# A change to a kernel

A Trainium2 kernel in raw Bass. Each change is traced through the code before it is run; then its result is given, and at the end why.

## The inputs

From the reference program:

~~~python
D_MODEL = 1024
BATCH = 1
SEQ = 512
DEPTH = 2
CHUNK = 64
MIX_WIDTH = D_MODEL
ATT_HEADS = 8
ATT_HEAD_DIM = 64
ATT_WIDTH = ATT_HEADS * ATT_HEAD_DIM
LEFT_CHUNKS = 8
BAND = (LEFT_CHUNKS + 1) * CHUNK
REL_CLIP = 256
RET_HEADS = 4
RET_HEAD_DIM = 128
RET_WIDTH = RET_HEADS * RET_HEAD_DIM
SPLIT_WIDTHS = (ATT_WIDTH, ATT_WIDTH, ATT_WIDTH, ATT_WIDTH,
                RET_WIDTH, RET_WIDTH, RET_WIDTH, RET_WIDTH)
IN_WIDTH = sum(SPLIT_WIDTHS)
EPS = 1e-6
ROPE_BASE = 10000.0
NEG_INF = -1e30
N_A = DEPTH // 2
N_B = DEPTH - N_A
N_HEADS = 16
HEAD_DIM = D_MODEL // N_HEADS
D_FF = 2816
CONV_WIDTH = 31
Q_BLOCK = 128
RMS_EPS = 1e-6
LN_EPS = 1e-5
HALF_STEP = 0.5
_drawn_inputs = setup_inputs
def setup_inputs(seed=0):
    out = dict(first_inputs(seed))
    for name, value in second_inputs(seed + 1).items():
        if name != "x":
            out[name + "_2"] = value
    return out
def setup_inputs(seed=0):
    import zlib
    import numpy as np
    out = dict(_drawn_inputs(seed))
    spreads = {}
    factors = {'rel_bias': 6.923,
     'ffn1_norm_2': 4.979,
     'mix_norm_2': 4.387,
     'ffn2_norm_2': 5.97,
     'conv_b_pw1_2': 26.036,
     'conv_b_dw_2': 20.044,
     'conv_ln_g_2': 16.39,
     'conv_ln_b_2': 32.674,
     'conv_b_pw2_2': 22.935,
     'kv_norm_2': 17.345,
     'final_norm_2': 8.742}
    for name, (base, spread) in spreads.items():
        noise = np.random.default_rng([zlib.crc32(name.encode()), seed]).standard_normal(out[name].shape)
        drawn = base * np.exp(spread * noise) if base else spread * noise
        out[name] = __import__('jax').numpy.asarray(drawn.astype(out[name].dtype))
    for name, factor in factors.items():
        out[name] = (out[name] * factor).astype(out[name].dtype)
    return out
~~~

## The kernel

This version passes the check below. Parts that the changes do not touch are left out, as marked.

~~~python
import math
import numpy as np
import concourse.bass as bass
from concourse import mybir
P = 128
DEPTH = 2
D_MODEL = 1024
SEQ = 512
KD = D_MODEL // P
ST = SEQ // P
ATT_HEADS, ATT_DIM = 8, 64
ATT_PAIRS = ATT_HEADS // 2
BAND_CHUNK = 64
REL_CLIP = 256
RET_HEADS, RET_DIM = 4, 128
SB_HEADS, SB_DIM = 16, 64
SB_PAIRS = SB_HEADS // 2
D_FF = 2816
KF = D_FF // P
# ... lines 20 to 26 stand in the diff
MASK = 2.0 ** 100
ROPE_BASE = 10000.0
CHUNK = 16 * P
DOWN_CHUNK = KF_HALF * P
VECS = [
    ("norm0", KD), ("norm1", KD), ("final_gain", KD),
    ("ffn1_norm0", KD), ("ffn1_norm1", KD), ("mix_norm0", KD), ("mix_norm1", KD),
# ... lines 34 to 39 stand in the diff
    VCOL[_name] = N_VECS
    N_VECS += _n
class Tally:
    def __init__(self, sem):
        self.sem, self.count, self.offset = sem, 0, 0
    def inc(self, instruction, by=1):
        instruction.then_inc(self.sem, by)
        self.count += by
    def now(self):
        return self.count + self.offset
class Loop:
    def __init__(self, eng, start, end, per):
        self.eng, self.start, self.end, self.per = eng, start, end, per
    def __enter__(self):
        self.before = {t: t.count for t in self.per}
        self.fori = self.eng.Fori(self.start, self.end)
        i = self.fori.__enter__()
        for t, m in self.per.items():
            t.offset = (i - self.start) * m
        return i
    def __exit__(self, *error):
        if error[0] is None:
            for t, m in self.per.items():
                assert t.count - self.before[t] == m, (t.count - self.before[t], m)
                t.count, t.offset = self.before[t] + (self.end - self.start) * m, 0
        return self.fori.__exit__(*error)
ROUND = 16
# ... lines 67 to 81 left out
def plan():
# ... lines 83 to 90 left out
    first, uses, c, u = {}, {}, 0, 0
    for name, chunks, used in order:
        first[name], uses[name] = c, u
# ... lines 94 to 96 left out
def build(nc, x_t, positions, vecs_d, bias_d, decay_d, w_feat, w_tok, w_out, w_up, w_down, w_pw1, w_pw2,
# ... lines 98 to 100 left out
    order, first, uses = plan()
    def sb(name, shape, dt=f32):
        return nc.alloc_sbuf_tensor(name, shape, dt)
    raw = sb("raw", [P, 2, CHUNK])
    w_hi = sb("w_hi", [P, 2, CHUNK], f32r)
    w_lo = sb("w_lo", [P, 2, CHUNK], f32r)
# ... lines 107 to 109 left out
    vecs = sb("vecs", [P, N_VECS])
    tmp = sb("tmp", [P, 6, SEQ])
    sq_sum = sb("sq_sum", [P, SEQ])
    rms_b = sb("rms_b", [P, SEQ])
    ident = sb("ident", [P, P])
    ones = sb("ones", [P, P])
# ... lines 116 to 120 left out
    small = sb("small", [P, 64])
    rms_t = small[:, 0:4]
    root_t = small[:, 4:8]
    eps_rms = small[:, 8:9]
    eps_ln = small[:, 9:10]
    neg_max = small[:, 48:52]
    row_sum = small[:, 52:56]
    row_inv = small[:, 56:60]
    ret_root = small[:, 16:24]
    ret_inv = small[:, 24:32]
    mean_t = small[:, 32:36]
    square_t = small[:, 36:40]
    scratch = small[:, 40:41]
    zeros = small[:, 44:48]
    base = nc.sbuf_base
    words = 2 * KF * SEQ
    def region(name, word, shape, dt=f32):
        assert word + math.prod(shape[1:]) <= words, name
        return nc.alloc_sbuf_tensor_at(name, shape, dt, offset=base + 4 * word)
    hid_hi = region("hid_hi", 0, [P, KF, SEQ], f32r)
    hid_lo = region("hid_lo", KF * SEQ, [P, KF, SEQ], f32r)
    qk = region("qk", 0, [P, 8, SEQ])
# ... lines 143 to 145 left out
    decay = region("decay", 10240, [P, RET_HEADS, SEQ])
    rope = region("rope", 14336, [P, 2, SEQ])
    q_st = region("q_st", 15360, [P, 2, SEQ])
    k_st = region("k_st", 16384, [P, 2, SEQ])
    v_st = region("v_st", 17408, [P, 2, ST, P])
    score = region("score", 18432, [P, 4, SEQ])
    pos_raw = region("pos_raw", 20480, [P, SEQ], i32)
    rope_rms = region("rope_rms", 18432, [P, 2, SEQ])
# ... lines 154 to 162 stand in the diff
    sb_q_st = region("sb_q_st", 12288, [P, 2, SEQ])
    sb_k_st = region("sb_k_st", 13312, [P, 2, SEQ])
    sb_v_st = region("sb_v_st", 14336, [P, 2, ST, P])
    Z_BANK = [0, 1, 2, 3, 6, 0, 1, 2, 3, 7, 0, 1, 2, 3, 6, 7]
    SPAN = [P * (r + 1) for r in range(ST)]
    SPAN_AT = [sum(SPAN[:r]) for r in range(ST)]
    soft_hi = region("soft_hi", 15360, [P, 2, sum(SPAN)], f32r)
    soft_lo = region("soft_lo", 17920, [P, 2, sum(SPAN)], f32r)
    stick = region("stick", 20480, [P, 4, SEQ])
    ps = nc.alloc_psum_tensor("ps", [P, 8, SEQ], f32)
    k_spill = nc.dram_tensor("k_spill", [P, KD, SEQ], f32).ap()
    v_spill = nc.dram_tensor("v_spill", [P, ST, D_MODEL], f32).ap()
    def semaphore(name):
        return nc.alloc_semaphore(name)
    raw_full = [semaphore("raw_full0"), semaphore("raw_full1")]
    hi_ready = semaphore("hi_ready")
    lo_ready = semaphore("lo_ready")
    chunk_done = semaphore("chunk_done")
    banks_free = [semaphore("banks_free0"), semaphore("banks_free1")]
# ... lines 182 to 215 left out
    ret_scores = semaphore("ret_scores")
    ret_values = semaphore("ret_values")
    ret_squares = semaphore("ret_squares")
    ret_sums = semaphore("ret_sums")
    ret_roots = semaphore("ret_roots")
    ret_invs = semaphore("ret_invs")
    ret_rows = semaphore("ret_rows")
    angles_ready = semaphore("angles_ready")
    rope_made = semaphore("rope_made")
    conv_summed = semaphore("conv_summed")
    mean_sums = semaphore("mean_sums")
    mean_ready = semaphore("mean_ready")
    mean_rows = semaphore("mean_rows")
    ln_scaled = semaphore("ln_scaled")
    ln_out = semaphore("ln_out")
# ... lines 231 to 236 stand in the diff
    ln_hi = semaphore("ln_hi")
    spilled = semaphore("spilled")
    refilled = semaphore("refilled")
    sb_z = semaphore("sb_z")
    sb_abs = semaphore("sb_abs")
    sb_log = semaphore("sb_log")
    sb_soft = semaphore("sb_soft")
    sb_arg = semaphore("sb_arg")
    sb_exp = semaphore("sb_exp")
    sb_values = semaphore("sb_values")
    stored = semaphore("stored")
    dve_link = semaphore("dve_link")
    act_link = semaphore("act_link")
    pool_link = semaphore("pool_link")
# ... lines 251 to 266 left out
    def col(name, j=0):
        return vecs[:, bass.ds(VCOL[name] + j, 1)]
# ... lines 269 to 275 left out
    def _(sp):
        def stream(name, source, start=0, end=None):
            c0, w = first[name], width(name)
            def pair(i):
                for s in range(2):
                    if c0 or not isinstance(i, int) or i:
                        sp.wait_ge(lo_ready, c0 + 2 * i + s - 1)
                    sp.dma_start(raw[:, s, 0:w], source[2 * i + s, :, :]).then_inc(raw_full[s], 16)
            pairs = phase_chunks[name] // 2 if end is None else end
            if c0 and pairs - start > 1:
                with sp.Fori(start, pairs) as i:
                    pair(i)
            else:
                for i in range(start, pairs):
                    pair(i)
        sp.dma_start(vecs[:, :], vecs_d).then_inc(vecs_loaded, 16)
        sp.dma_start(raw[:, 0, :], w_feat[0, 0, :, :]).then_inc(raw_full[0], 16)
        for half in range(2):
            for k in range(KD // 2 * half, KD // 2 * (half + 1)):
                sp.dma_start(x[:, k, :], x_t[k, :, :]).then_inc(x_loaded[half], 16)
        sp.dma_start(raw[:, 1, :], w_feat[0, 1, :, :]).then_inc(raw_full[1], 16)
        for l in range(DEPTH):
            if l == 0:
                stream("att_in0", w_feat[0, 0:6], 1)
                sp.dma_start(pos_raw[:, :], positions.partition_broadcast(P)).then_inc(pos_loaded, 16)
            else:
                sp.wait_ge(y_split, 8)
            sp.dma_start(bias[:, :, :], bias_d[l].rearrange("h p n -> p h n")).then_inc(bias_loaded, 16)
            if l:
                stream(f"att_in{l}", w_feat[l, 0:6])
            stream(f"att_v{l}", w_tok[l, 0:2])
            stream(f"ret_in{l}", w_feat[l, 6:12])
            sp.wait_ge(heads_out, ATT_PAIRS * (l + 1))
            sp.dma_start(decay[:, :, :], decay_d.rearrange("h p n -> p h n")).then_inc(decay_loaded, 16)
            stream(f"ret_v{l}", w_tok[l, 2:4])
            stream(f"out{l}", w_out[l])
# ... lines 312 to 318 stand in the diff
        stream("v0", w_v[0:2])
        stream("v1", w_v[2:4])
        sp.wait_ge(banks_free[0], uses["k"] + 2)
        sp.wait_ge(banks_free[1], uses["k"] + 2)
        sp.dma_start(k_spill, sb_k[:, :, :]).then_inc(spilled, 16)
        stream("up2", w_up[2])
        stream("down2", w_down[2])
        stream("q", w_q, 0, 1)
        sp.wait_ge(spilled, 32)
        sp.wait_ge(chunk_done, first["q"])
        sp.dma_start(sb_k[:, :, :], k_spill).then_inc(refilled, 16)
        sp.dma_start(sb_v[:, :, :], v_spill).then_inc(refilled, 16)
# ... lines 331 to 334 left out
        for k in range(KD):
            sp.wait_ge(x_updated, updates["final"] + KD + k + 1)
            sp.dma_start(out_t[k, :, :], x[:, k, :]).then_inc(stored, 16)
        sp.wait_ge(stored, 16 * KD)
    @block.gpsimd
    def _(pool):
        link = Tally(pool_link)
        def low_pair(name, i):
            w = width(name)
            for s in range(2):
                pool.wait_ge(hi_ready, first[name] + 2 * i + s + 1)
                nc.gpsimd.tensor_tensor(w_lo[:, s, 0:w], raw[:, s, 0:w], w_hi[:, s, 0:w].bitcast(f32),
                                        ALU.subtract).then_inc(lo_ready, 1)
        def low_parts(name):
            if phase_chunks[name] > 2:
                with pool.Fori(0, phase_chunks[name] // 2) as i:
                    low_pair(name, i)
            else:
                low_pair(name, 0)
# ... lines 354 to 359 left out
        pool.wait_ge(pool_link, link.now())
# ... lines 361 to 366 left out
        def stage_v(s, v_cols):
            nc.gpsimd.tensor_copy(v_st[:, s, :, :], v_tok[:, :, bass.ds(v_cols, P)]).then_inc(v_staged, 1)
        for l in range(DEPTH):
            low_parts(f"att_in{l}")
            for s in range(2):
                pool.wait_ge(banks_free[s], uses[f"att_in{l}"] + 2)
# ... lines 373 to 385 left out
            for s in range(2):
                pool.wait_ge(banks_free[s], uses[f"ret_in{l}"] + 2)
# ... lines 388 to 393 left out
            for head in range(2, RET_HEADS):
                pool.wait_ge(ret_values, RET_HEADS * l + head - 1)
                stage_qk(head % 2, None, RET_HEADS + head)
                stage_v(head % 2, head * P)
            low_parts(f"out{l}")
        for n in range(2):
# ... lines 400 to 415 stand in the diff
        low_parts("up2")
        low_parts("down2")
        low_parts("q")
        def stage_sb_qk(s, pair):
            nc.gpsimd.tensor_copy(sb_q_st[:, s, :], sb_q[:, pair, :])
            nc.gpsimd.tensor_copy(sb_k_st[:, s, :], sb_k[:, pair, :]).then_inc(staged, 1)
        def stage_sb_v(s, pair):
            nc.gpsimd.tensor_copy(sb_v_st[:, s, :, :], sb_v[:, :, bass.ds(pair * P, P)]).then_inc(v_staged, 1)
        pool.wait_ge(banks_free[0], uses["q"] + 1)
# ... lines 425 to 429 left out
        for s in range(2):
            pool.wait_ge(banks_free[s], uses["q"] + 2)
# ... lines 432 to 440 left out
    def _(act):
        link = Tally(act_link)
        def high_part(name, i, s, ahead=0):
            c = first[name] + 2 * i + s
            w = width(name)
            act.wait_ge(raw_full[s], 16 * (first[name] // 2 + i + 1))
            if first[name] or not isinstance(i, int) or i:
                act.wait_ge(chunk_done, c - 1)
            nc.scalar.activation(w_hi[:, s, 0:w], raw[:, s, 0:w], ACT.Copy).then_inc(hi_ready, 1)
        def norm_root(name):
            root_of(name)
            row_of(name)
        def root_of(name):
            if name == "up0":
                act.wait_ge(square_t_ready, 1)
            elif name == "ln":
                act.wait_ge(ln_sums, KD)
            else:
                act.wait_ge(sums_done, sum_no[name] + 1)
            nc.scalar.activation(root_t, square_t if name == "up0" else ps[:, 6, 0:ST], ACT.Sqrt,
                                 scale=1.0 / D_MODEL, bias=eps_ln if name == "ln" else eps_rms)\
                .then_inc(root_ready, 1)
        def row_of(name):
            act.wait_ge(rms_row_done, norm_no[name] + 1)
            nc.scalar.activation(rms_b[:, :], ps[:, 7, :], ACT.Copy).then_inc(rms_ready, 1)
        def layer(name, finish, norm=False, second_rounded=False):
            at = phase_names.index(name)
            following = phase_names[at + 1] if at + 1 < len(phase_names) else None
            pairs = phase_chunks[name] // 2
            def pair(i, last=False, first_pair=False):
                if not (first_pair and second_rounded):
                    high_part(name, i, 1)
                if norm and first_pair:
                    norm_root(name)
                if not first_pair:
                    finish(i, 0)
                if not last:
                    high_part(name, i + 1, 0)
                elif following:
                    high_part(following, 0, 0)
                if first_pair:
                    finish(i, 0)
                finish(i, 1)
            pair(0, last=pairs == 1, first_pair=True)
            if pairs > 3:
                with act.Fori(1, pairs - 1) as i:
                    pair(i)
            elif pairs == 3:
                pair(1)
            if pairs > 1:
                pair(pairs - 1, last=True)
        def nothing(i, s):
            pass
        def square(norm, j, slot):
            act.wait_ge(x_updated, updates[norm] + j + 1)
            act.wait_ge(squares_summed, KD * sum_no[norm] + j)
            nc.scalar.activation(tmp[:, slot, :], x[:, j, :], ACT.Square).then_inc(squares_ready, 1)
        def squares_of_two(norm):
            def finish(i, s):
                square(norm, 4 * i + 2 * s, 4)
                square(norm, 4 * i + 2 * s + 1, 5)
            return finish
# ... lines 503 to 514 left out
        def gate_in_place(name, func, bias_name=None):
            def finish(i, s):
# ... lines 517 to 519 left out
                nc.scalar.activation(tmp[:, s, :], tmp[:, s, :], func, bias=bias_col).then_inc(gate_out, 1)
            return finish
        def values_by_token(name, target):
            def finish(i, s):
                if s == 0:
                    return
                act.wait_ge(chunk_done, first[name] + 2)
                for t in range(ST):
                    ins = nc.scalar.activation(target[:, t, :], ps[:, 4 + t, :], ACT.Copy,
                                               scale=rms_t[:, t:t + 1])
                ins.then_inc(v_ready, 1)
# ... lines 531 to 533 left out
        for j in range(KD):
# ... lines 535 to 539 left out
            nc.scalar.activation(tmp[:, 4 + j % 2, :], x[:, j, :], ACT.Square).then_inc(squares_ready, 1)
        act.wait_ge(eps_made, 1)
        for l in range(DEPTH):
# ... lines 543 to 548 left out
            if l == 0:
                for t in range(2):
                    act.wait_ge(angles_ready, t + 1)
                    nc.scalar.activation(rope[:, t, :], tmp[:, t, :], ACT.Sin).then_inc(rope_made, 1)
# ... lines 553 to 579 left out
            with act.Fori(0, RET_HEADS // 2) as i:
                h0 = RET_HEADS * l + 2 * i
                for s in range(2):
                    act.wait_ge(ret_values, h0 + s + 1)
                    nc.scalar.activation(tmp[:, s, :], ps[:, 4 + s, :], ACT.Square).then_inc(ret_squares, 1)
                for s in range(2):
                    act.wait_ge(ret_sums, h0 + s + 1)
                    nc.scalar.activation(ret_root[:, ST * s:ST * (s + 1)], ps[:, 2 + s, 0:ST],
                                         ACT.Sqrt, scale=1.0 / RET_DIM, bias=eps_rms).then_inc(ret_roots, 1)
            layer(f"out{l}", squares_of_two(["att_in1", "final_gain"][l]))
            if l == DEPTH - 1:
                root_of("final_gain")
                for j in range(KD):
                    if j == KD // 2:
                        row_of("final_gain")
                        high_part("up0", 0, 1)
                    square("up0", j, 4 + j % 2)
        def feed_forward(n, next_norm):
            layer(f"up{n}", gate_in_place(f"up{n}", ACT.Silu), norm=n != 2, second_rounded=n == 0)
            layer(f"down{n}", squares_of_down(next_norm))
        feed_forward(0, "pw1")
        layer("pw1", gate_in_place("pw1", ACT.Sigmoid, "b_pw1"), norm=True)
        for m, j in enumerate(CONV_ON_PE):
# ... lines 603 to 616 stand in the diff
                                 bias=col("ln_b", j)).then_inc(ln_out, 1)
            act.wait_ge(ln_out, j + 1)
            nc.scalar.activation(x_hi[:, j, :], conv_out[:, j, :], ACT.Copy).then_inc(ln_hi, 1)
        layer("pw2", squares_of_two("up1"))
        feed_forward(1, "k")
        layer("k", nothing, norm=True)
        for half in range(2):
            layer(f"v{half}", values_by_token(f"v{half}", sb_v[:, :, SEQ * half:SEQ * (half + 1)]))
        act.wait_ge(v_ready, v_no["v1"] + 1)
        act.dma_start(v_spill, sb_v[:, :, :]).then_inc(spilled, 16)
        feed_forward(2, "q")
        layer("q", nothing, norm=True)
        def sb_functions(step, i):
            if step in (0, 7):
                nc.scalar.preload_act_table_set("natural_log_exp_and_others")
# ... lines 632 to 640 left out
            if is_unit(units, i, u):
                t = tmp[:, u % 4, 0:SPAN[u % ST]]
                act.wait_ge(sb_abs, ROUND * i + u + 1)
                nc.scalar.activation(t, t, ACT.Exp, scale=-1.0).then_inc(act_link, 1)
# ... lines 645 to 652 left out
    def _(dve):
        link = Tally(dve_link)
        def then(instruction):
            link.inc(instruction)
            dve.wait_ge(dve_link, link.now())
        def split(j, gain, count):
            g = col(gain, j)
            then(nc.vector.tensor_scalar(x_hi[:, j, :], x[:, j, :], g, None, ALU.mult))
            nc.vector.scalar_tensor_tensor(out=x_lo[:, j, :], in0=x[:, j, :], scalar=g,
                                           in1=x_hi[:, j, :].bitcast(f32), op0=ALU.mult,
                                           op1=ALU.subtract).then_inc(count, 1)
# ... lines 664 to 679 left out
        def invert_root(norm):
            n = norm_no[norm]
            dve.wait_ge(root_ready, n + 1)
            if norm == "up0":
                then(nc.vector.reciprocal(root_t, root_t))
                nc.vector.tensor_tensor(rms_t, rms_t, root_t, ALU.mult).then_inc(rms_t_ready, 1)
# ... lines 686 to 695 left out
        def scaled(name, target, tile0=0, factor=None):
            def body(i):
                for s in range(2):
                    dve.wait_ge(chunk_done, first[name] + 2 * i + s + 1)
                    for t in range(2):
                        out, src = target[:, tile0 + 4 * i + 2 * s + t, :], ps[:, 2 * s + t, :]
                        if factor is None:
                            ins = nc.vector.tensor_tensor(out, src, rms_b[:, :], ALU.mult)
                        else:
                            ins = nc.vector.scalar_tensor_tensor(out=out, in0=src, scalar=factor,
                                                                 in1=rms_b[:, :], op0=ALU.mult, op1=ALU.mult)
                    ins.then_inc(banks_free[s], 1)
            return body
        def gate_arguments(name, i, base_gate):
            for s in range(2):
                dve.wait_ge(chunk_done, first[name] + 2 * i + s + 1)
# ... lines 712 to 715 left out
                nc.vector.memset(scratch, 0.0).then_inc(banks_free[s], 1)
        def wait_rms(norm):
            dve.wait_ge(rms_ready, norm_no[norm] + 1)
        def update_two(name, norm, bias_name=None):
            clear_sum(norm)
            for c in range(4):
                dve.wait_ge(chunk_done, first[name] + c + 1)
                for t in range(2):
                    j = 2 * c + t
                    src = ps[:, 2 * (c % 2) + t, :]
                    if bias_name:
                        ins = nc.vector.scalar_tensor_tensor(out=x[:, j, :], in0=src, scalar=col(bias_name, j),
                                                             in1=x[:, j, :], op0=ALU.add, op1=ALU.add)
                    else:
                        ins = nc.vector.tensor_tensor(x[:, j, :], src, x[:, j, :], ALU.add)
# ... lines 731 to 788 left out
        for l in range(DEPTH):
# ... lines 790 to 822 left out
            def att_vectors(step, i):
# ... lines 824 to 844 left out
                if is_unit(units, i, old):
                    probs = score[:, c, 0:P * (old % ST + 1)]
                    dve.wait_ge(dve_link, link.now())
# ... lines 848 to 850 left out
                if is_unit(units, i, u) and u % 8 == 7:
# ... lines 852 to 854 left out
                    nc.vector.tensor_tensor(dst, ps[:, 4 + u // 8 % 2, :], dst, ALU.mult).then_inc(heads_out, 1)
# ... lines 856 to 863 left out
            for i in range(2):
                for s in range(2):
                    dve.wait_ge(chunk_done, first[name] + 2 * i + s + 1)
                    for t in range(2):
                        src, half = ps[:, 2 * s + t, :], RET_DIM // 2
# ... lines 869 to 873 left out
                    nc.vector.memset(scratch, 0.0).then_inc(banks_free[s], 1)
# ... lines 875 to 878 left out
            dve.wait_ge(chunk_done, first[f"out{l}"])
# ... lines 880 to 912 left out
            else:
# ... lines 914 to 927 left out
                then(nc.vector.tensor_tensor(square_t, ps[:, 6, 0:ST], rms_t, ALU.mult))
                nc.vector.tensor_tensor(square_t, square_t, rms_t, ALU.mult).then_inc(square_t_ready, 1)
                wait_rms("final_gain")
                for j in range(KD):
                    ins = nc.vector.tensor_tensor(x[:, j, :], x[:, j, :], rms_b[:, :], ALU.mult)
                then(ins)
        feed_forward(0, "up0", "pw1", "pw1", "mix_norm0")
        name = "pw1"
# ... lines 936 to 989 stand in the diff
        dve.wait_ge(centred, KD)
        for j in range(KD):
            nc.vector.tensor_tensor(conv_out[:, j, :], conv_out[:, j, :], rms_b[:, :], ALU.mult)\
                .then_inc(ln_scaled, 1)
        for j in range(KD):
            dve.wait_ge(ln_hi, j + 1)
            nc.vector.tensor_tensor(x_lo[:, j, :], conv_out[:, j, :], x_hi[:, j, :].bitcast(f32),
                                    ALU.subtract).then_inc(y_split, 1)
# ... lines 998 to 1003 left out
        dve.wait_ge(chunk_done, first["up2"])
# ... lines 1005 to 1009 left out
        dve.wait_ge(chunk_done, first["o"])
        units = SB_HEADS * ST
        def sb_vectors(step, i):
# ... lines 1013 to 1027 left out
            if is_unit(units, i, old):
# ... lines 1029 to 1032 left out
                dve.wait_ge(dve_link, link.now())
                then(nc.vector.tensor_copy(soft_hi[:, head % 2, at], t))
                nc.vector.tensor_tensor(soft_lo[:, head % 2, at], t, soft_hi[:, head % 2, at].bitcast(f32),
                                        ALU.subtract).then_inc(sb_soft, 1)
            u = step - 7
            if is_unit(units, i, u) and u % 8 == 7:
                pair, src = 2 * i + u // 8, ps[:, 4 + u // 8 % 2, :]
# ... lines 1040 to 1050 left out
        for j in range(KD):
            nc.vector.scalar_tensor_tensor(out=x[:, j, :], in0=x[:, j, :], scalar=col("final_norm", j),
                                           in1=rms_b[:, :], op0=ALU.mult, op1=ALU.mult).then_inc(x_updated, 1)
    @block.tensor
    def _(pe):
# ... lines 1056 to 1059 left out
        def sum_over_features(source, bank, first_col, done):
            for c in range(ST):
                ins = nc.tensor.matmul(ps[:, bank, first_col + c:first_col + c + 1],
                                       source[:, P * c:P * (c + 1)], ones[:, 0:1], start=True, stop=True)
            ins.then_inc(done, 1)
        def rows_of(by_token, bank, done):
            for c in range(ST):
                ins = nc.tensor.matmul(ps[:, bank, P * c:P * (c + 1)],
                                       by_token[:, c:c + 1].to_broadcast([P, P]), ident[:, :],
                                       start=True, stop=True)
            ins.then_inc(done, 1)
# ... lines 1071 to 1076 left out
        def two_tiles(name, i, s, split_count=None, split_base=0, between={}):
            pe.wait_ge(lo_ready, first[name] + 2 * i + s + 1)
            for k in range(KD):
                if split_count is not None:
                    pe.wait_ge(split_count, split_base + k + 1)
                for t in range(2):
                    at = (KD * t + k) * P
                    ins = product(ps[:, 2 * s + t, :], w_hi[:, s, at:at + P], w_lo[:, s, at:at + P],
# ... lines 1085 to 1089 left out
        def layer(name, norm=None, split_name=None, after_pair=None):
            def sums():
                norm_sums(norm)
            def rows():
                norm_rows(norm)
            fitted = [{}, {}]
            if norm == "att_in0":
                fitted = [{KD - 1: sums}, {2: rows}]
            elif norm == "up0":
                fitted = [{2: lambda: norm_rows("final_gain"), KD - 1: sums}, {KD - 1: rows}]
            elif norm:
                fitted = [{KD // 2: sums, KD - 1: rows}, {}]
            if norm and updates.get(norm) is not None:
                pe.wait_ge(x_updated, updates[norm] + (KD if norm != "up0" else 0))
            def pair(i, first_pair=False):
                for s in range(2):
                    if not isinstance(uses[name] + i, int) or uses[name] + i:
                        pe.wait_ge(banks_free[s], uses[name] + i)
                    if first_pair and s == 0 and split_name:
                        two_tiles(name, i, s, x_split, KD * split_no[split_name], fitted[0])
                    elif first_pair and s:
                        two_tiles(name, i, s, between=fitted[1])
                    else:
                        two_tiles(name, i, s)
            pair(0, True)
            n = phase_chunks[name] // 2
            if n > 3 and after_pair is None:
                with pe.Fori(1, n) as i:
                    pair(i)
            else:
                for i in range(1, n):
                    pair(i)
                    if after_pair:
                        after_pair(i)
        def values_layer(name):
            for half in range(2):
                pe.wait_ge(lo_ready, first[name] + half + 1)
                for kk in range(KD // 2):
                    k, at = KD // 2 * half + kk, SEQ * kk
                    for t in range(ST):
                        tok = slice(P * t, P * (t + 1))
                        ins = product(ps[:, 4 + t, :], x_hi[:, k, tok], x_lo[:, k, tok],
# ... lines 1132 to 1144 left out
        def down_layer(n, next_norm):
            name = f"down{n}"
            hidden = hidden_before[f"up{n}"]
            def tiles(i, first_pair=False):
                for s in range(2):
# ... lines 1150 to 1153 left out
                    for half in range(2):
# ... lines 1155 to 1157 left out
                        for kk in range(KF_HALF):
                            k, at = KF_HALF * half + kk, P * kk
                            ins = product(ps[:, 2 * s, :], w_hi[:, half, at:at + P], w_lo[:, half, at:at + P],
# ... lines 1161 to 1166 left out
        for l in range(DEPTH):
# ... lines 1168 to 1171 left out
            def att_products(step, i):
# ... lines 1173 to 1184 left out
                if is_unit(units, i, u):
# ... lines 1186 to 1189 left out
                    for kt in range(qt + 1):
                        ins = nc.tensor.transpose(ps[:, 2 + b, P * kt:P * (kt + 1)],
                                                  score[:, u % 4, P * kt:P * (kt + 1)], ident[:, :])
                    ins.then_inc(transposed, 1)
                u = step - 5
                if is_unit(units, i, u) and u % ST == ST - 1:
# ... lines 1196 to 1204 left out
                    for kt in range(ST):
                        ins = nc.tensor.matmul(ps[e:e + ATT_DIM, 4 + s, P * kt:SEQ],
                                               v_st[:, s, kt, e:e + ATT_DIM], source[:, kt, P * kt:SEQ],
                                               start=kt == 0, stop=kt == ST - 1, skip_group_check=True)
                    ins.then_inc(values_done, 1)
# ... lines 1210 to 1216 left out
            for s in range(2):
                pe.wait_ge(banks_free[s], uses[f"ret_in{l}"] + 3)
            with pe.Fori(0, RET_HEADS // 2) as i:
# ... lines 1220 to 1230 left out
                def values(s):
                    source = prob_t if s == 0 else ret_masked_odd
                    pe.wait_ge(masked_ready, ST * (h0 + s + 1))
                    for kt in range(ST):
                        ins = nc.tensor.matmul(ps[:, 4 + s, P * kt:SEQ], v_st[:, s, kt, :],
                                               source[:, kt, P * kt:SEQ], start=kt == 0, stop=kt == ST - 1,
                                               skip_group_check=True)
                    ins.then_inc(ret_values, 1)
# ... lines 1239 to 1246 left out
                for s in range(2):
                    pe.wait_ge(ret_squares, h0 + s + 1)
                    sum_over_features(tmp[:, s, :], 2 + s, 0, ret_sums)
                for s in range(2):
                    pe.wait_ge(ret_invs, h0 + s + 1)
                    rows_of(ret_inv[:, ST * s:ST * (s + 1)], 6 + s, ret_rows)
            out_layer(f"out{l}", ["att_in1", "final_gain"][l])
            if l == DEPTH - 1:
# ... lines 1255 to 1287 stand in the diff
            for c in range(ST):
                ins = nc.tensor.matmul(ps[:, 6, c:c + 1], tmp[:, 4 + j % 2, P * c:P * (c + 1)], ones[:, 0:1],
                                       start=False, stop=j == KD - 1, skip_group_check=True)
            ins.then_inc(ln_sums, 1)
        norm_rows("ln")
        out_layer("pw2", "up1")
        layer("up1", "up1", "up1")
# ... lines 1295 to 1305 left out
        for s in range(2):
            pe.wait_ge(banks_free[s], uses["q"] + 2)
        units = SB_HEADS * ST
        def sb_products(step, i):
            u = step
            if is_unit(units, i, u):
# ... lines 1312 to 1317 left out
                nc.tensor.matmul(ps[:, Z_BANK[u % ROUND], 0:SPAN[r]], sb_k_st[e:e + SB_DIM, s, P * kt:P * (kt + 1)],
                                 sb_q_st[e:e + SB_DIM, s, P * kt:SEQ], start=True, stop=False,
                                 skip_group_check=True)
                nc.tensor.matmul(ps[:, Z_BANK[u % ROUND], 0:P], ident_r[:, :], mask_r[:, :], start=False, stop=True,
                                 skip_group_check=True).then_inc(sb_z, 1)
            u = step - 5
            if is_unit(units, i, u):
# ... lines 1325 to 1332 left out
                nc.tensor.matmul(ps[e:e + SB_DIM, 4 + s, P * kt:SEQ], sb_v_st[:, s, kt, e:e + SB_DIM],
                                 stick[:, u % 4, 0:SPAN[r]], start=r == 0, stop=r == ST - 1,
                                 skip_group_check=True).then_inc(sb_values, 1)
            u = step - 3
            if is_unit(units, i, u):
                head, r = u // ST, u % ST
                pe.wait_ge(sb_soft, ROUND * i + u + 1)
                for later in range(r + 1):
                    weights = neg_upto if later == r else neg_ones
                    at = slice(SPAN_AT[later], SPAN_AT[later] + SPAN[later])
                    for part in (soft_hi, soft_lo):
                        ins = nc.tensor.matmul(ps[:, Z_BANK[u % ROUND], P * (r - later):SPAN[r]], weights[:, :],
                                               part[:, head % 2, at], start=False,
                                               stop=later == r and part is soft_lo, skip_group_check=True)
                ins.then_inc(sb_arg, 1)
# ... lines 1348 to 1354 left out
def kernel(**inputs):
# ... lines 1356 to 1380 left out
    pw1 = a["conv_w_pw1_2"][0]
    def columns(v):
        return v.reshape(-1, P).T
    taps = a["conv_w_dw_2"][0].reshape(CONV_WIDTH, KD, P).transpose(2, 1, 0).reshape(P, -1)
    freq = (1.0 / ROPE_BASE ** np.linspace(0.0, 1.0, RET_DIM // 2)).astype(np.float32)
    vecs = {
        "norm0": columns(a["norm_gain"][0]), "norm1": columns(a["norm_gain"][1]),
        "final_gain": columns(a["final_gain"]), "kv_norm": columns(a["kv_norm_2"]),
        "final_norm": columns(a["final_norm_2"]), "b_pw1": columns(a["conv_b_pw1_2"][0]),
# ... lines 1390 to 1396 stand in the diff
    place = (ST - 1) * P + np.arange(P)[:, None] - np.arange(SEQ)[None, :]
    place = np.clip(place, -REL_CLIP, REL_CLIP) + REL_CLIP
    bias_t = np.take(a["rel_bias"], place, axis=2)
    gap = np.abs(np.arange(SEQ)[None, :] - np.arange(P)[:, None])
    log_g = np.log1p(-np.exp2(-5.0 - np.arange(RET_HEADS)))
    decay_t = np.exp(gap[None] * log_g[:, None, None]) * RET_DIM ** -0.5
    decay_t[:, BAND_CHUNK:P, 0:BAND_CHUNK] = 0.0
# ... lines 1404 to 1421 left out
~~~

## The check

Each version is built for the chip and then run in the instruction-level simulator with its race detector on. The run must end, and the outputs must be finite and agree with the reference within bounds. A version can fail by a data race, a semaphore race, a deadlock, NaN or inf, wrong values, a read of memory that it has not written, or a refusal by the build. The simulator fills memory that was never written with NaN and refuses most reads of bytes that still belong to an earlier tile. The race detector takes semaphore waits and drains, with what follows from them, as order. Queue order serves between TensorE's matmuls and transposes, except in the row-tile case below; on another engine it does not order a compute instruction's write after an earlier compute instruction's read, whatever the distance. It also counts as data races, when nothing orders them, two engines on one PSUM bank and 32-partition quadrant, reads included; two matmuls from different row tiles of one tiling mode into one bank and quadrant; and two Pool instructions in which different Q7 cores both read or both write the same 16 partitions, the cores being counted from each operand's start partition. A wait on an engine's compute instruction covers its earlier compute instructions. Most reads of SBUF or PSUM bytes last written under another tensor's name are refused, padding included.

## Change 1, to the kernel above

~~~diff
--- before.py
+++ after.py
@@ -20,7 +20,14 @@
 KF_HALF = KF // 2
 CONV_WIDTH = 31
 CONV_PAD = CONV_WIDTH - 1
-CONV_ON_PE = (0, 1, 2)
+CONV_ON_PE = (4, 5, 6, 7)
+CONV_ON_DVE = (0, 1, 2, 3)
+SHIFTS = 4
+TAP_GROUPS = 8
+CB = P // SHIFTS
+CONV_COLS = SEQ + CONV_PAD + 2
+SHIFTED = SEQ + SHIFTS * (TAP_GROUPS - 1)
+TAPS_A_CHUNK = 9
 RMS_EPS = 1e-6
 LN_EPS = 1e-5
 NEG_INF = -1e30
@@ -34,6 +41,7 @@
     ("ffn2_norm0", KD), ("ffn2_norm1", KD), ("kv_norm", KD), ("final_norm", KD),
     ("b_pw1", 2 * KD), ("b_dw", KD), ("ln_g", KD), ("ln_b", KD), ("b_pw2", KD),
     ("w_dw", KD * CONV_WIDTH), ("inv_freq", 1),
+    ("same", CB), ("w_shifted", len(CONV_ON_PE) * TAP_GROUPS * SHIFTS),
 ]
 VCOL, N_VECS = {}, 0
 for _name, _n in VECS:
@@ -154,9 +162,10 @@
     prob_t = region("prob_t", 20480, [P, ST, SEQ])
     prob_t_odd = tmp[:, 0:ST, :]
     ret_masked_odd = region("ret_masked_odd", 18432, [P, ST, SEQ])
-    conv_in = region("conv_in", 0, [P, KD, SEQ + CONV_PAD])
-    conv_out = region("conv_out", 4336, [P, KD, SEQ])
-    taps_diag = region("taps_diag", 8432, [P, len(CONV_ON_PE), CONV_WIDTH, P])
+    conv_in = region("conv_in", 0, [P, KD, CONV_COLS])
+    conv_out = region("conv_out", 4352, [P, KD, SEQ])
+    taps_diag = region("taps_diag", 8448, [P, len(CONV_ON_PE), TAP_GROUPS, SHIFTS, CB])
+    shifted = region("shifted", 12544, [P, len(CONV_ON_PE), SHIFTS, SHIFTED])
     sb_q = region("sb_q", 0, [P, KD, SEQ])
     sb_k = region("sb_k", 4096, [P, KD, SEQ])
     sb_v = region("sb_v", 8192, [P, ST, D_MODEL])
@@ -231,6 +240,7 @@
     centred = semaphore("centred")
     diag_ready = semaphore("diag_ready")
     conv_gated = semaphore("conv_gated")
+    shifts_made = semaphore("shifts_made")
     conv_done = semaphore("conv_done")
     conv_moved = semaphore("conv_moved")
     ln_sums = semaphore("ln_sums")
@@ -312,7 +322,15 @@
         stream("up0", w_up[0])
         stream("down0", w_down[0])
         stream("pw1", w_pw1)
-        stream("pw2", w_pw2)
+        for m, j in enumerate(CONV_ON_PE):
+            sp.wait_ge(conv_gated, m + 1)
+            for shift in range(SHIFTS):
+                for b in range(SHIFTS):
+                    sp.dma_start(shifted[CB * shift:CB * (shift + 1), m, b, :],
+                                 conv_in[CB * b:CB * (b + 1), j, shift:shift + SHIFTED]).then_inc(shifts_made, 16)
+            if m == 1:
+                stream("pw2", w_pw2, 0, 1)
+        stream("pw2", w_pw2, 1)
         stream("up1", w_up[1])
         stream("down1", w_down[1])
         stream("k", w_k)
@@ -400,16 +418,17 @@
             low_parts(f"up{n}")
             low_parts(f"down{n}")
             if n == 0:
+                low_pair("pw1", 0)
                 pool.wait_ge(chunk_done, first["pw1"])
-                for m, j in enumerate(CONV_ON_PE):
-                    col0 = VCOL["w_dw"] + CONV_WIDTH * j
-                    low_pair("pw1", m)
+                same = vecs[:, VCOL["same"]:VCOL["same"] + CB]
+                for m in range(len(CONV_ON_PE)):
+                    col0 = VCOL["w_shifted"] + TAP_GROUPS * SHIFTS * m
                     nc.gpsimd.tensor_tensor(
-                        taps_diag[:, m, :, :], ident[:, :].unsqueeze(1).to_broadcast([P, CONV_WIDTH, P]),
-                        vecs[:, col0:col0 + CONV_WIDTH].unsqueeze(2).to_broadcast([P, CONV_WIDTH, P]),
-                        ALU.mult).then_inc(diag_ready, 1)
-                low_pair("pw1", 3)
-                low_parts("pw2")
+                        taps_diag[:, m, :, :, :].rearrange("p g b c -> p (g b) c"),
+                        same.unsqueeze(1).to_broadcast([P, TAP_GROUPS * SHIFTS, CB]),
+                        vecs[:, col0:col0 + TAP_GROUPS * SHIFTS].unsqueeze(2)
+                        .to_broadcast([P, TAP_GROUPS * SHIFTS, CB]), ALU.mult).then_inc(diag_ready, 1)
+                low_pair("pw2", 1)
         low_parts("k")
         low_parts("v0")
         low_parts("v1")
@@ -603,14 +622,15 @@
             act.wait_ge(conv_done, m + 1)
             nc.scalar.activation(conv_out[:, j, :], ps[:, 4 + m % 2, :], ACT.Identity, bias=col("b_dw", j))\
                 .then_inc(conv_moved, 1)
-        act.wait_ge(mean_sums, 1)
-        nc.scalar.activation(mean_t, ps[:, 6, 0:ST], ACT.Copy, scale=1.0 / D_MODEL).then_inc(mean_ready, 1)
+        nc.scalar.preload_act_table_set("sqrt_and_others")
         for j in range(KD):
             act.wait_ge(centred, j + 1)
             if j >= 2:
                 act.wait_ge(ln_sums, j - 1)
             nc.scalar.activation(tmp[:, 4 + j % 2, :], conv_out[:, j, :], ACT.Square).then_inc(squares_ready, 1)
-        norm_root("ln")
+        root_of("ln")
+        nc.scalar.preload_act_table_set("silu_and_others")
+        row_of("ln")
         for j in range(KD):
             act.wait_ge(ln_scaled, j + 1)
             nc.scalar.activation(conv_out[:, j, :], conv_out[:, j, :], ACT.Silu, scale=col("ln_g", j),
@@ -936,54 +956,68 @@
         invert_root(name)
         wait_rms(name)
         then(nc.vector.memset(conv_in[:, :, 0:CONV_PAD], 0.0))
+        then(nc.vector.memset(conv_in[:, :, CONV_PAD + SEQ:CONV_COLS], 0.0))
         w_dw = VCOL["w_dw"]
-        def gate(j, s):
+        def gate(j):
+            s = j % 2
             dve.wait_ge(chunk_done, first[name] + j + 1)
             nc.vector.tensor_tensor(tmp[:, s, :], ps[:, 2 * s + 1, :], rms_b[:, :], ALU.mult)\
                 .then_inc(gate_in, 1)
             nc.vector.tensor_tensor(tmp[:, 2 + s, :], ps[:, 2 * s, :], rms_b[:, :], ALU.mult)\
                 .then_inc(banks_free[s], 1)
-        def gated(j, s, i, done):
-            dve.wait_ge(banks_free[s], uses[name] + i + 1)
+        def gated(j):
+            s = j % 2
+            dve.wait_ge(banks_free[s], uses[name] + j // 2 + 1)
             dve.wait_ge(gate_out, gates_before[name] + j + 1)
-            done(nc.vector.scalar_tensor_tensor(out=conv_in[:, j, CONV_PAD:CONV_PAD + SEQ],
-                                                in0=tmp[:, 2 + s, :], scalar=col("b_pw1", j),
-                                                in1=tmp[:, s, :], op0=ALU.add, op1=ALU.mult))
-        def conv_pair(i, slots=(0, 1)):
-            for s in slots:
-                j = 2 * i + s
-                gate(j, s)
-                if s and len(slots) == 2:
-                    add_sums(j - 1)
-                gated(j, s, i, then)
-                sums = [conv_out[:, j, :], tmp[:, 4, :]]
-                for tap in range(CONV_WIDTH):
-                    w = vecs[:, bass.ds(w_dw + CONV_WIDTH * j + tap, 1)]
-                    src, acc = conv_in[:, j, tap:tap + SEQ], sums[tap % 2]
-                    if tap >= 2:
-                        dve.wait_ge(dve_link, link.now() - 1)
-                    if tap == 0:
-                        link.inc(nc.vector.tensor_scalar(acc, src, w, col("b_dw", j), ALU.mult, ALU.add))
-                    elif tap == 1:
-                        link.inc(nc.vector.tensor_scalar(acc, src, w, None, ALU.mult))
-                    else:
-                        link.inc(nc.vector.scalar_tensor_tensor(out=acc, in0=src, scalar=w, in1=acc,
-                                                                op0=ALU.mult, op1=ALU.add))
-            add_sums(j)
-        def add_sums(j):
-            dve.wait_ge(dve_link, link.now())
-            nc.vector.tensor_tensor(conv_out[:, j, :], conv_out[:, j, :], tmp[:, 4, :], ALU.add)\
-                .then_inc(conv_summed, 1)
-        for j in CONV_ON_PE:
-            gate(j, j % 2)
-            gated(j, j % 2, j // 2, lambda ins: ins.then_inc(conv_gated, 1))
-        conv_pair(1, slots=(1,))
-        with Loop(dve, 2, KD // 2, {link: 2 * (CONV_WIDTH + 1)}) as i:
-            conv_pair(i)
-        dve.wait_ge(conv_summed, KD - len(CONV_ON_PE))
+            out = nc.vector.scalar_tensor_tensor(out=conv_in[:, j, CONV_PAD:CONV_PAD + SEQ],
+                                                 in0=tmp[:, 2 + s, :], scalar=col("b_pw1", j),
+                                                 in1=tmp[:, s, :], op0=ALU.add, op1=ALU.mult)
+            if j in CONV_ON_PE:
+                out.then_inc(conv_gated, 1)
+            else:
+                link.inc(out)
+                gated_at[j] = link.now()
+        def low(name, c):
+            dve.wait_ge(hi_ready, first[name] + c + 1)
+            nc.vector.tensor_tensor(w_lo[:, c % 2, :], raw[:, c % 2, :], w_hi[:, c % 2, :].bitcast(f32),
+                                    ALU.subtract).then_inc(lo_ready, 1)
+        gated_at, sum_at = {}, [0, 0]
+        def tap_of(j, tap):
+            w = vecs[:, bass.ds(w_dw + CONV_WIDTH * j + tap, 1)]
+            src, acc = conv_in[:, j, tap:tap + SEQ], [conv_out[:, j, :], tmp[:, 4, :]][tap % 2]
+            if tap == 0:
+                dve.wait_ge(dve_link, gated_at[j])
+                link.inc(nc.vector.tensor_scalar(acc, src, w, col("b_dw", j), ALU.mult, ALU.add))
+            elif tap == 1:
+                link.inc(nc.vector.tensor_scalar(acc, src, w, None, ALU.mult))
+            else:
+                dve.wait_ge(dve_link, sum_at[tap % 2])
+                link.inc(nc.vector.scalar_tensor_tensor(out=acc, in0=src, scalar=w, in1=acc,
+                                                        op0=ALU.mult, op1=ALU.add))
+            sum_at[tap % 2] = link.now()
+            if tap == CONV_WIDTH - 1:
+                dve.wait_ge(dve_link, link.now())
+                nc.vector.tensor_tensor(conv_out[:, j, :], conv_out[:, j, :], tmp[:, 4, :], ALU.add)\
+                    .then_inc(conv_summed, 1)
+        n_taps = CONV_WIDTH * len(CONV_ON_DVE)
+        taken = 0
+        for c in range(KD):
+            gate(c)
+            if c + 2 < KD:
+                low(name, c + 2)
+            else:
+                low("pw2", c + 2 - KD)
+            gated(c)
+            until = TAPS_A_CHUNK * (c + 1) if c + 1 < KD else n_taps
+            for n in range(taken, until):
+                tap_of(CONV_ON_DVE[n // CONV_WIDTH], n % CONV_WIDTH)
+            taken = until
+        dve.wait_ge(conv_summed, len(CONV_ON_DVE))
+        dve.wait_ge(conv_moved, len(CONV_ON_PE))
         dve.wait_ge(mean_rows, 1)
         for j in range(KD):
-            nc.vector.tensor_tensor(conv_out[:, j, :], conv_out[:, j, :], ps[:, 7, :], ALU.subtract)\
+            nc.vector.scalar_tensor_tensor(out=conv_out[:, j, :], in0=ps[:, 7, :], scalar=-1.0 / D_MODEL,
+                                           in1=conv_out[:, j, :], op0=ALU.mult, op1=ALU.add)\
                 .then_inc(centred, 1)
         invert_root("ln")
         wait_rms("ln")
@@ -1255,33 +1289,32 @@
                 norm_sums("final_gain")
         layer("up0", "up0", "up0")
         down_layer(0, "pw1")
+        layer("pw1", "pw1", "pw1")
         def tile_taps(m):
             pe.wait_ge(diag_ready, m + 1)
-            pe.wait_ge(conv_gated, m + 1)
+            pe.wait_ge(shifts_made, 16 * SHIFTS * SHIFTS * (m + 1))
             if m >= 2:
                 pe.wait_ge(conv_moved, m - 1)
-            for tap in range(CONV_WIDTH):
-                ins = nc.tensor.matmul(ps[:, 4 + m % 2, :], taps_diag[:, m, tap, :],
-                                       conv_in[:, CONV_ON_PE[m], tap:tap + SEQ],
-                                       start=tap == 0, stop=tap == CONV_WIDTH - 1)
+            for g in range(TAP_GROUPS):
+                for b in range(SHIFTS):
+                    ins = nc.tensor.matmul(ps[CB * b:CB * (b + 1), 4 + m % 2, :], taps_diag[:, m, g, b, :],
+                                           shifted[:, m, b, SHIFTS * g:SHIFTS * g + SEQ],
+                                           start=g == 0, stop=g == TAP_GROUPS - 1, skip_group_check=True)
             ins.then_inc(conv_done, 1)
-        def taps_after(i):
-            for m in {1: [], 2: [0], 3: [1, 2]}[i]:
-                tile_taps(m)
-        layer("pw1", "pw1", "pw1", after_pair=taps_after)
-        nc.tensor.matmul(ps[:, 6, 0:ST], ident[:, :], zeros, start=True, stop=False, skip_group_check=True)
-        by_vector = [j for j in range(KD) if j not in CONV_ON_PE]
-        for j in by_vector[:-1] + list(CONV_ON_PE) + by_vector[-1:]:
+        def add_to_mean(j, start=False, stop=False):
             if j in CONV_ON_PE:
                 pe.wait_ge(conv_moved, CONV_ON_PE.index(j) + 1)
             else:
-                pe.wait_ge(conv_summed, by_vector.index(j) + 1)
-            for c in range(ST):
-                ins = nc.tensor.matmul(ps[:, 6, c:c + 1], conv_out[:, j, P * c:P * (c + 1)], ones[:, 0:1],
-                                       start=False, stop=j == by_vector[-1], skip_group_check=True)
-        ins.then_inc(mean_sums, 1)
-        pe.wait_ge(mean_ready, 1)
-        rows_of(mean_t, 7, mean_rows)
+                pe.wait_ge(conv_summed, CONV_ON_DVE.index(j) + 1)
+            return nc.tensor.matmul(ps[:, 7, :], ones[:, :], conv_out[:, j, :], start=start, stop=stop)
+        for m in range(len(CONV_ON_PE)):
+            tile_taps(m)
+            if m < 3:
+                add_to_mean(CONV_ON_DVE[m], start=m == 0)
+            if m:
+                add_to_mean(CONV_ON_PE[m - 1])
+        add_to_mean(CONV_ON_DVE[3])
+        add_to_mean(CONV_ON_PE[3], stop=True).then_inc(mean_rows, 1)
         nc.tensor.matmul(ps[:, 6, 0:ST], ident[:, :], zeros, start=True, stop=False, skip_group_check=True)
         for j in range(KD):
             pe.wait_ge(squares_ready, KD * norm_no["ln"] + j + 1)
@@ -1390,7 +1423,11 @@
         "b_dw": columns(a["conv_b_dw_2"][0]), "ln_g": columns(a["conv_ln_g_2"][0]),
         "ln_b": columns(a["conv_ln_b_2"][0]), "b_pw2": columns(a["conv_b_pw2_2"][0]), "w_dw": taps,
         "inv_freq": np.concatenate([freq, freq]).reshape(P, 1),
+        "same": np.tile(np.eye(CB), (SHIFTS, 1)).astype(np.float32),
     }
+    wide = np.concatenate([a["conv_w_dw_2"][0], np.zeros((1, D_MODEL), np.float32)])
+    wide = wide.reshape(TAP_GROUPS, SHIFTS, KD, SHIFTS, CB)[:, :, list(CONV_ON_PE)]
+    vecs["w_shifted"] = wide.transpose(1, 4, 2, 0, 3).reshape(P, -1)
     for l in range(DEPTH):
         for n in ("ffn1_norm", "mix_norm", "ffn2_norm"):
             vecs[f"{n}{l}"] = columns(a[f"{n}_2"][l])
~~~

### Trace

1. The diff, in order.
- Constants: convolution blocks 4-7 go to PE and 0-3 to DVE. SHIFTS=4, TAP_GROUPS=8, CB=32, CONV_COLS=544, SHIFTED=540.
- `VECS`: adds `same` (32 columns) and `w_shifted` (128).
- Regions: `conv_in` and `taps_diag` resized, `conv_out` moved; `shifted` is new.
- Semaphores: `shifts_made` is new.
- SP: 16 DMAs per m into `shifted`; the `pw2` stream is cut in two.
- Pool: `low_pair("pw1", 0)`, a new diagonal build, and `low_pair("pw2", 1)` only.
- ACT: no `mean_t`; two table preloads; `norm_root` is split.
- DVE: new gate/low/tap loop, with `lo_ready` incremented from DVE; centring reads bank 7.
- PE: taps through 32-column tiles into banks 4/5; mean summed in bank 7.
- Host: `same` and `w_shifted`.

2. Regions. `conv_in` is 8·544=4352 words, `conv_out` ends at 8448, `taps_diag` 4·8·4·32=4096 ends at 12544, and `shifted` 4·4·540=8640 ends at 21184. `words` is 2·22·512=22528, so all fit. The DMA source end 3+540=543 is within 544, and the last matmul slice 28+512=540 is within 540. `vecs` grows by 640 bytes. The space closes.

3. Convolution arithmetic. Tap is 4g+shift. `shifted[32*shift+c, m, b, x]` holds `conv_in[32b+c, j, shift+x]`. The host transpose gives rows (shift, c) and columns (m, g, b), and `col0` steps 32 per m in (g b) order. The product with `same` places each weight on its column c. Tap 31 has weight zero and reads columns up to 542, which the added memset of 542:544 and the gated data make finite. Values close.

4. PE output tiles. K=128 puts every matmul in one row tile, and b selects quadrant 32b. `start=g == 0` is given once per quadrant; the Trainium skill's PSUM page states that the cleared region is bank × written quadrants, so the four groups do not disturb each other. Bank reuse at m>=2 waits `conv_moved`. This closes. In bank 7 the first mean matmul waits `conv_summed` 1, which DVE reaches after `wait_rms`, so ACT's copy of the previous row is over.

5. Old bytes under `shifted` and `taps_diag`. These held hidden data of `down0`. Pool waits `chunk_done` first["pw1"]; SP waits `conv_gated`, which follows a pw1 `chunk_done`. The down matmuls are complete by then. All (shift, b) pairs are written under the new name. This closes.

6. `lo_ready` now has two incrementing engines. Pool makes pw1 chunks 0 and 1; DVE makes 2 to 7. With F=first["pw1"], are they ordered? PE for chunk 1 executes `pe.wait_ge(lo_ready, first[name] + 2 * i + s + 1)`, that is F+2, meant for Pool's chunk 1.
DVE's `low(name, 2)` waits `hi_ready` F+3. That comes from ACT's `high_part(name, 1, 0)`, which needs the second raw[0] load and `chunk_done` F+1. SP issues that load after `lo_ready` F+1, which is chunk 0 alone. `gate(0)` waits `chunk_done` F+1, chunk 0 alone. The norm pieces of PE are fitted into chunk 0 (`{KD // 2: sums, KD - 1: rows}`), so `wait_rms` does not need chunk 1 either.
Nothing on that chain contains Pool's subtraction for chunk 1. Pool chunk 1 and DVE chunk 2 may therefore increment in either order, and the wait for F+2 can be met by either. If DVE's arrives first, PE reads `w_lo[:, 1]` unfinished. This is a semaphore race, at the first pair of pw1.

7. `shifts_made`. PE waits `16 * SHIFTS * SHIFTS * (m + 1)`: 256, 512, 768, 1024. SP issues the m=1 DMAs after `conv_gated` 2, without waiting for m=0's DMAs. Does anything else hold them? DVE reaches `gated(5)` after `gate(5)`, `low` and nine taps, none of which waits `shifts_made`. So at the wait for 256, increments of m=1 can stand in for missing ones of m=0. The Trainium skill's DMA page warns of just this: in-flight DMAs sharing one semaphore can fill one another's count, and completion is not FIFO per issuing engine. This is a second semaphore race of the same kind; the wait for 1024 alone is complete.

8. DVE taps and `tmp[:, 4, :]`. Per chunk nine taps run: c=0 takes n=0..8, c=3 takes 27..35, c=7 takes 63..123. At n=30 the closing add of block 0 reads `tmp[:, 4, :]` and increments only `conv_summed`. At n=31, tap 0 of block 1 waits `gated_at[1]`, a link value older than that add. At n=32, tap 1 writes `tmp[:, 4, :]` with no wait. Queue order on DVE does not order a write after an earlier read under this check, so this is a data race, met at c=3. The removed `gated(j, s, i, then)` had supplied a full wait after each add.

9. Gate buffers. `gate(2)` rewrites `tmp[:, 0]` after `gated(0)` read it. Tap 0 waits `gated_at[0]`, covering it. For c=1, tap 11 waits tap 9, which follows `gated(1)`. For c=6, tap 2 of the chunk's taps likewise covers `gated(6)`. This closes.

10. Progress of the DVE loop. For c=0..5 `low` handles pw1 chunks 2..7; ACT's order high, finish, high, finish supplies each `hi_ready` in time (chunk 4 after `gate_in` 3, chunk 5 after `gate_in` 4). c=6 takes pw2 chunk 0, whose rounding comes from `high_part(following, 0, 0)` in the last pw1 pair, and whose load follows `conv_gated` 2, already given.
c=7 calls `low("pw2", 1)`, waiting `hi_ready` first["pw2"]+2. ACT rounds that chunk only as the first instruction of `layer("pw2", squares_of_two("up1"))`, `second_rounded` being False. Before it ACT waits `conv_done` 4 and `centred`. `conv_done` 4 needs `conv_gated` 4, which `gated(7)` gives after `low("pw2", 1)`. DVE waits for ACT, ACT for PE, PE for SP, SP for DVE. This is a deadlock on every schedule that reaches the last chunk.

11. The rest. `mean_ready` and `mean_sums` lose both ends together. The preloads carry no semaphore. `centred` reads bank 7 after `mean_rows`, and -1/D_MODEL turns the sum into the mean. These close.

12. Weighing. Three kinds of fault follow from the printed lines: the semaphore races of steps 6 and 7, the write-after-read of step 8, and the deadlock of step 10. In program time the `lo_ready` race is met at pw1 chunk 1, the `tmp` race at c=3, and the deadlock at c=7. The missing order in step 6 exists on every schedule, although whether the counts really swap depends on timing. If the detector reports only after the run, the deadlock would be seen instead. The forecast is a failure, most likely reported first as a semaphore race on `lo_ready` or `shifts_made`, with the deadlock close behind.

Verdict before the run: it fails with a semaphore race (chance of passing: 2 in 100).

### Result

The version failed with a semaphore race.

~~~text
SemaphoreRace: DVE (I-4439) increments semaphore 103:lo_ready from 80 to 81 and is not ordered after SP (I-12870)'s wait for it >= 80, which can be met by Pool (I-941) (incremented it to 80) and also by this update: on hardware the wait may pass after either.
~~~

## Trying a fix

Step 6 found it. F is 78: Pool's `low_pair("pw1", 0)` raises `lo_ready` to 80, DVE's chunk 2 to 81; SP's wait for 80 guards the load of chunk 3. DVE must first wait for 80. Steps 7, 8 and 10 are mended too.

~~~diff
--- before.py
+++ after.py
@@ -325,4 +325,6 @@
         for m, j in enumerate(CONV_ON_PE):
             sp.wait_ge(conv_gated, m + 1)
+            if m:
+                sp.wait_ge(shifts_made, 16 * SHIFTS * SHIFTS * m)
             for shift in range(SHIFTS):
                 for b in range(SHIFTS):
@@ -619,4 +621,5 @@
         feed_forward(0, "pw1")
         layer("pw1", gate_in_place("pw1", ACT.Sigmoid, "b_pw1"), norm=True)
+        high_part("pw2", 0, 1)
         for m, j in enumerate(CONV_ON_PE):
             act.wait_ge(conv_done, m + 1)
@@ -638,5 +641,5 @@
             act.wait_ge(ln_out, j + 1)
             nc.scalar.activation(x_hi[:, j, :], conv_out[:, j, :], ACT.Copy).then_inc(ln_hi, 1)
-        layer("pw2", squares_of_two("up1"))
+        layer("pw2", squares_of_two("up1"), second_rounded=True)
         feed_forward(1, "k")
         layer("k", nothing, norm=True)
@@ -1000,4 +1003,6 @@
                 nc.vector.tensor_tensor(conv_out[:, j, :], conv_out[:, j, :], tmp[:, 4, :], ALU.add)\
                     .then_inc(conv_summed, 1)
+                dve.wait_ge(conv_summed, CONV_ON_DVE.index(j) + 1)
+        dve.wait_ge(lo_ready, first[name] + 2)
         n_taps = CONV_WIDTH * len(CONV_ON_DVE)
         taken = 0
~~~

DVE's increments now follow Pool's 80, and Pool's 89 follows DVE's 88 through `ln_scaled` and ACT. Each batch of `shifted` loads waits for the one before, the closing add is awaited, and ACT rounds `pw2` chunk 1 before `conv_done`, needing only `gate(7)` and a load after `lo_ready` 86. The counts close. The risk is a hidden fault in the new convolution or in left-out lines; a pass is likely. Chance of passing: 82 in 100.

The patched version passed the check.

The pass confirms the five edits together under the check, not on a chip, and proves none of them alone. The patch cures the race. Its forecast says "needing only `gate(7)` and a load after `lo_ready` 86"; that load also follows `conv_gated` 2 and, now, `shifts_made` 256. The SP waits give up the overlap of one m's loads with the next; one semaphore for each m would keep it.

## Why change 1 failed

A wait for a count is safe from an uncounted increment that is ordered after the wait, or after the increments which it counted; the message asks for that order. The base kernel had it because Pool made every pw1 increment of `lo_ready`. By the code a chip could be harmed: SP may overwrite `raw[:, 1]`, and PE may read `w_lo[:, 1]`, before Pool has finished.

The trace in hindsight. Step 6 decided it and holds: it named both incrementers, the value F+2 and the missing chain. It showed the collision at PE's wait; the message reports SP's wait for the same value.

The failing run settles step 6 only. The faults of steps 7, 8 and 10 were not reported in it, and the patch mends all four at once. By the code each of the three was there, step 8's by the check's rule for a write after an earlier read on DVE, and the patched version has none of them: SP waits `shifts_made` before each later batch, DVE waits `conv_summed` after each closing add, and `high_part("pw2", 0, 1)` stands ahead of the `conv_done` waits, with `second_rounded=True`.

To carry over. When part of a counted series of increments moves to a second engine, check for every wait on the count that the increments it does not count are ordered after those it counts, or after the wait itself. Check also whether its new wait needs an instruction that its own later work releases.
